# A change to a kernel

A Trainium2 kernel in raw Bass. Each change is traced through the code before it is run; then its result is given, and at the end why.

## The inputs

From the reference program:

~~~python
D_MODEL = 1024
BATCH = 1
SEQ = 512
DEPTH = 2
GRID_W = 64
CTX_LEN = 256
N_MIXERS = 2
N_CONV_LAYERS = (DEPTH + 1) // 2
N_ATTN_LAYERS = DEPTH // 2
CONV_WIDTH = 31
HEAD_DIM = 64
N_HEADS = D_MODEL // HEAD_DIM
N_KV_HEADS = N_HEADS // 4
GQA_GROUP = N_HEADS // N_KV_HEADS
QKV_DIM = (N_HEADS + 2 * N_KV_HEADS) * HEAD_DIM
WINDOW = 128
BLOCK = 128
ROPE_BASE = 10000.0
D_FF = 2816
FFN_CONV_WIDTH = 3
EPS = 1e-6
NEG = -1e30
DEPTH_2 = 1
MEM_LEN = 256
RMS_EPS = 1e-6
F_GROUPS = 8
F_GROUP_DIM = 64
F_WIDTH = F_GROUPS * F_GROUP_DIM
MLA_HEADS = 8
QK_NOPE_DIM = 64
QK_ROPE_DIM = 32
V_HEAD_DIM = 64
Q_LORA_RANK = 384
KV_LORA_RANK = 256
ROPE_THETA = 10000.0
Q_BLOCK = 128
MLA_OUT = MLA_HEADS * V_HEAD_DIM
MIX_WIDTH = F_WIDTH + MLA_OUT
IN_WIDTH = F_WIDTH + Q_LORA_RANK + KV_LORA_RANK + QK_ROPE_DIM
IN_SPLITS = (F_WIDTH, F_WIDTH + Q_LORA_RANK, F_WIDTH + Q_LORA_RANK + KV_LORA_RANK)
MEM_HEADS = 4
MEM_HEAD_DIM = D_MODEL // MEM_HEADS
N_EXPERTS = 16
CAPACITY_FACTOR = 2
def setup_inputs(seed=0):
    out = dict(first_inputs(seed))
    for name, value in second_inputs(seed + 1).items():
        if name != "x":
            out[name + "_2"] = value
    return out
def setup_inputs(seed=0):
    import zlib
    import numpy as np
    out = dict(_drawn_inputs(seed))
    spreads = {}
    factors = {'norm1_g': 3.033,
     'conv_b_pw1': 7.6,
     'conv_b_dw': 4.733,
     'conv_ln_g': 2.764,
     'conv_ln_b': 7.015,
     'conv_b_pw2': 5.133,
     'attn_sink': 64.0,
     'ffn_b_dw': 3.63,
     'g_mix_2': 4.56,
     'g_q_lat_2': 8.0,
     'g_kv_lat_2': 8.0,
     'g_mem_q_2': 8.0,
     'g_mem_kv_2': 8.0,
     'g_ffn_2': 4.058,
     'g_final_2': 8.017}
    for name, (base, spread) in spreads.items():
        noise = np.random.default_rng([zlib.crc32(name.encode()), seed]).standard_normal(out[name].shape)
        drawn = base * np.exp(spread * noise) if base else spread * noise
        out[name] = jnp.asarray(drawn.astype(out[name].dtype))
    for name, factor in factors.items():
        out[name] = (out[name] * factor).astype(out[name].dtype)
    return out
~~~

## The kernel

This version passes the check below. Parts that the changes do not touch are left out, as marked.

~~~python
import collections
import math
from contextlib import contextmanager
import numpy as np
import concourse.bass as bass
from concourse import mybir
F32 = mybir.dt.float32
F32R = mybir.dt.float32r
I32 = mybir.dt.int32
ACT = mybir.ActivationFunctionType
ALU = mybir.AluOpType
AX = mybir.AxisListType
P = 128
D = 1024
KD = D // P
HALF_K = KD // 2
LAT, CTX = 512, 256
TOK = LAT + CTX
# ... lines 19 to 21 left out
LAT_AT, CTX_AT = PAD, PAD + LAT + 2 * PAD
# ... lines 23 to 29 left out
HEADS, KV_HEADS, HEAD_DIM = 16, 4, 64
# ... lines 31 to 33 left out
RAWS, SPLITS = 4, 2
# ... lines 35 to 41 left out
LATENT, BOTH, CONTEXT = [(0, LAT)], [(0, LAT), (LAT, TOK)], [(LAT, TOK)]
# ... lines 43 to 81 left out
        self.expert_landed = [nc_sem(f"expert_landed{i}") for i in range(N_SLOTS)]
        first = self.expert_landed[-1].num + 1
        self.banks = [first, first + STAGE_SEMS]
# ... lines 85 to 87 left out
        self.small_end = base + 8192
        at = self.small_end
        self.X = self.at("X", [P, KD, TOK], F32, at)
# ... lines 91 to 116 left out
    def at(self, name, shape, dtype, offset):
        size = 4 * math.prod(shape[1:])
        assert offset % 32 == 0 and offset + size <= self.top, (name, offset, size, self.top)
        return self.nc.alloc_sbuf_tensor_at(name, shape, dtype, offset=offset)
# ... lines 121 to 125 left out
    def use_table_of(self, act, function):
        act.activation(self.WARM[:, self.warmed:self.warmed + 1], self.EPSC[:], function)
        self.warmed += 1
    def region(self, start, end):
        return Region(self, start, end)
# ... lines 131 to 150 left out
        self.prog, self.at_, self.end = prog, (start + 31) // 32 * 32, end
    def take(self, name, shape, dtype=F32):
        t = self.prog.at(f"{name}_{self.prog.stage_no}", shape, dtype, self.at_)
        self.at_ += (4 * math.prod(shape[1:]) + 31) // 32 * 32
        assert self.at_ <= self.end, (name, self.at_ - self.end)
        return t
def f32(ap):
    return ap.bitcast(F32)
# ... lines 159 to 176 left out
    to, u = ahead(g, i, s, RAWS)
    if to is None:
        return
    slot = (g.base + s) % RAWS
# ... lines 181 to 183 left out
    to, _ = ahead(g, i, s, SPLITS)
    if to is None:
        return
    at = g.base + s + SPLITS
# ... lines 188 to 192 left out
    to, _ = ahead(g, i, s, SPLITS)
    if to is None:
        return
    at = g.base + s + SPLITS
# ... lines 197 to 213 left out
def multiply(prog, pe, g, i, s, xh, xl, segments, psum_free, before=0, ready=None):
    slot = (g.base + s) % SPLITS
    pe.wait_ge(prog.weights_lo, g.base + 4 * i + s + 1)
    pe.wait_ge(psum_free, before + 4 * i + s + 1)
    to = (before + s) % 4
    last = None
# ... lines 220 to 229 left out
def multiply_all(prog, pe, g, xh, xl, segments, psum_free, ready, wait=lambda i, s: None, before=0):
# ... lines 231 to 252 left out
def multiply_first(prog, pe, g, xh, xl, segments, psum_free, ready, wait=lambda i, s: None, before=0):
# ... lines 254 to 269 left out
    prog.first_ring = prog.at("ADAW_0", [P, ADA_RING, 4 * 512], F32, prog.arena + 45536)
# ... lines 271 to 275 left out
    loaded, consts, silu = prog.sem("loaded"), prog.sem("consts"), prog.sem("silu")
# ... lines 277 to 301 left out
    def __init__(self, prog, first, end, ring, rows, products=None, turned_at=None, sem=None, landed=None, begun=0):
        self.prog, self.first, self.rounds, self.begun = prog, first, end - first, begun
        self.slots, self.rows = ring, rows
# ... lines 305 to 313 left out
        slot = (n - self.begun) % self.n_slots
# ... lines 315 to 337 left out
        at = 32 * (self.first + i)
# ... lines 339 to 349 left out
        prog = self.prog
# ... lines 351 to 375 left out
    at = 0
# ... lines 377 to 382 left out
    at = 0
# ... lines 384 to 387 left out
def sum_blocks(prog, pe, sums, x, segments, start, stop):
    for rows, _, cols, a, b in blocks(segments):
        last = pe.matmul(sums[rows, cols], prog.ONES[:, 0:32], x(a, b), start=start, stop=stop)
    return last
def spread_blocks(prog, pe, wide, narrow, segments):
    for rows, cols, _, a, b in blocks(segments):
        pick = prog.IDENT[:, rows.start:rows.start + 1].to_broadcast([P, P])
        last = pe.matmul(wide[:, a:b], pick, narrow[:, cols], start=True, stop=True)
# ... lines 396 to 399 left out
    def __init__(self, prog, gain, shift, segments, reg=None):
        self.prog, self.gain, self.shift, self.segments = prog, gain, shift, segments
# ... lines 402 to 409 left out
        self.mean = prog.PS[:, 2, :]
        self.squared, self.summed, self.root = prog.sem("squared"), prog.sem("summed"), prog.sem("root")
# ... lines 412 to 424 left out
        for to, of in narrow_parts(self.segments):
# ... lines 426 to 468 left out
        self.prog, self.sq, self.total = prog, squares, total
        prog.squares = total
        self.tok = total.shape[-1]
        self.squared, self.added = prog.sem("x_squared"), prog.sem("x_added")
# ... lines 473 to 516 left out
def conv_tap(prog, dve, steps, chunk, tap, others=0):
# ... lines 518 to 525 left out
def gated_convolution(prog, g, before):
    with prog.block("pw1") as block:
        before = before(prog.region(prog.arena, prog.arena + 26624))
# ... lines 529 to 531 left out
        prog.convolved = lambda k: C[:, k, :] if k < DVE_CHUNKS else V[:, k, 0:CLEN]
        sig = reg.take("SIG", [P, 2, TOK])
        rows = prog.at("ADAR_2", [P, 512], F32, prog.small_end + 24576)
# ... lines 535 to 540 left out
        psum_free, sigmoid, gated, padded = prog.sem("psum_free"), prog.sem("sigmoid"), prog.sem("gated"), prog.sem("pad")
# ... lines 542 to 626 left out
        def _(dve):
# ... lines 628 to 638 left out
            def step(i, s):
# ... lines 640 to 643 left out
                for t, a, b, at in pieces(BOTH):
                    to = (LAT_AT, CTX_AT)[t] + a - BOTH[t][0]
# ... lines 646 to 718 left out
class LayerNormSilu:
    def __init__(self, prog):
        self.prog = prog
# ... lines 722 to 726 left out
        rows = reg.take("ADAR", [P, 512])
        self.ada = Ada(prog, 3, 4, prog.late_ring, rows, [prog.PS[:, 2, 0:512]], prog.PS[:, 0, 0:192], landed=prog.ada_landed)
        self.spans = [(0, LAT, CLAT), (LAT, TOK, CCTX)]
        self.mean, self.rstd = prog.PS[:, 2, 0:TOK], prog.PS[:, 3, 0:TOK]
        self.mean_sum, self.var = prog.PS[:, 0, :], prog.PS[:, 1, :]
        self.summed, self.centred, self.squared = prog.sem("summed"), prog.sem("centred"), prog.sem("squared")
# ... lines 733 to 737 left out
    def on_scalar(self, act):
        act.wait_ge(self.summed, 1)
        for to, of in narrow_parts(BOTH):
# ... lines 741 to 750 left out
        for to, of in narrow_parts(BOTH):
            ins = act.activation(self.narrow[:, 1, to], self.var[:, of], ACT.Sqrt, bias=self.prog.EPSC[:, 0:1])
        ins.then_inc(self.root, 1)
        for k in range(KD):
# ... lines 755 to 757 left out
            act.activation(self.full[:, k % 2, :], self.tmp[:, k % 2, :], ACT.Silu, bias=self.prog.prm("ln_b", k),
                           scale=self.prog.prm("ln_g", k)).then_inc(self.act_full, 1)
# ... lines 760 to 902 left out
def conv_ffn(prog, ups, downs, layer, segments, gate, before, follow=None, totals=None):
    tok = segments[-1][1]
    with prog.block("ffn") as block:
# ... lines 906 to 910 left out
        centre, silu, tap = ([prog.sem(f"{n}{grp}") for grp in range(2)] for n in ("centre", "silu", "tap"))
        hidden, hid_hi, hid_lo = ([prog.sem(f"{n}{grp}") for grp in range(2)] for n in ("hidden", "hid_hi", "hid_lo"))
# ... lines 913 to 915 left out
        after = follow and follow(psum_free, 2 * per)
# ... lines 917 to 941 left out
        def _(act):
            def up(grp, i, s):
# ... lines 944 to 948 left out
                act.activation(like_made(Y[:, s, :], segments), made(prog, (at + s) % 4, segments), ACT.Identity, bias=coef(grp, i, s, 3),
                               scale=coef(grp, i, s, 1)).then_inc(centre[grp], 1)
# ... lines 951 to 971 left out
        def _(dve):
# ... lines 973 to 995 left out
            def down(grp, i, s):
                g, at = downs[grp], first(grp, True)
                u = 4 * i + s
                ends = grp == 1 and squares is not None and u == g.n - 1
# ... lines 1000 to 1056 left out
def window_qkv(prog, g, before):
    with prog.block("qkv") as block:
# ... lines 1059 to 1064 left out
        prog.MASKS = reg.take("MASKS", [P, 2, 5 * BLOCK])
# ... lines 1066 to 1070 left out
        rows = late.take("ADAR", [P, 512])
# ... lines 1072 to 1144 left out
        def _(act):
            norm.on_scalar(act)
            ada.keep_round(act, 0)
            for u in range(g.n):
# ... lines 1149 to 1151 left out
                act.activation(like_made(dest(u), segments(u)), made(prog, u % 4, segments(u)), ACT.Copy,
                               scale=-HEAD_DIM ** -0.5 if u in (2, 3) else 1.0).then_inc(psum_free, 1)
# ... lines 1154 to 1199 left out
def window_attention(prog, reg, psum_free, kept, loaded, roped, sined, ada):
# ... lines 1201 to 1250 left out
        for h, rows in enumerate(halves):
            pe.matmul(PS[:, h, CTX:2 * CTX], prog.QT[rows, t, b * BLOCK:(b + 1) * BLOCK],
                      prog.KT[rows, t // 4, LAT:TOK], start=True, stop=True)
        for h, rows in enumerate(halves):
# ... lines 1255 to 1258 left out
    def transposes(pe, n, some, first=0):
# ... lines 1260 to 1264 left out
        for g, group in enumerate(some, first):
# ... lines 1266 to 1268 left out
            for c in group:
                for h in range(2):
                    to = at % 2 * 512 + (2 * (c - group[0]) + h) * P
# ... lines 1272 to 1369 left out
QK = NOPE + ROPE
Q_RANK, KV_RANK = 384, 256
MEM_HEADS, MEM_DIM = 4, 256
EXPERTS, CAPACITY = 16, 64
# ... lines 1374 to 1376 left out
def mixing_input(prog, w_in, q_up, kv_up, psum_free, base):
# ... lines 1378 to 1384 left out
    prog.mix_end = reg.at_
# ... lines 1386 to 1391 left out
    NARROW = reg.take("NARROW", [P, 2, LAT // 4])
    KRAW = reg.take("KRAW", [P, LAT])
    Y = prog.Y = prog.region(prog.mix_end, prog.top).take("YF", [P, 4, 2, 4, P])
    SQ = prog.region(prog.mix_end + 9 * LAT * 4, prog.top).take("SQ5", [P, 5, LAT])
# ... lines 1396 to 1416 left out
    scale = -QK ** -0.5
# ... lines 1418 to 1423 left out
    squared, summed, root5 = prog.sem("squared5"), prog.sem("summed5"), prog.sem("root5")
# ... lines 1425 to 1446 left out
    X, XNH, XNL = prog.X, prog.XNH, prog.XNL
# ... lines 1448 to 1577 left out
    def on_scalar(act):
# ... lines 1579 to 1584 left out
        def keep_fourier(f):
            act.wait_ge(f_made, f + 1)
            t, half = f // 2, f % 2
# ... lines 1588 to 1593 left out
        for v, (g, u) in enumerate(units_of):
# ... lines 1595 to 1609 left out
            if v >= first_q:
                act.wait_ge(prog.unit_done, g.base + u + 1)
                act.wait_ge(psum_free, kept(v - 1))
                to, by = dest(v)
# ... lines 1614 to 1644 left out
    def on_vector(dve):
# ... lines 1646 to 1673 left out
        def rope(r):
            _, to, _, bank = roped[r]
# ... lines 1676 to 1696 left out
        def invert_roots():
            dve.wait_ge(first_root, 1)
            mean = Steps(dve, narrow)
# ... lines 1700 to 1708 left out
        def keep_input(v):
            to, by = dest(v)
# ... lines 1711 to 1751 left out
def latent_attention(prog):
    with prog.block("mla") as block:
# ... lines 1754 to 1765 left out
        banks = [PS[:, 2, 0:512], PS[:, 2, 512:1024]]
# ... lines 1767 to 1776 left out
        def rows(i):
            return slice(64 * (i % 2), 64 * (i % 2) + 64)
        @block.tensor
        def _(pe):
# ... lines 1781 to 1796 left out
            def fourier(c):
                to = (banks + outs)[c]
# ... lines 1799 to 1810 left out
            def transpose(n, i):
                pe.wait_ge(exped, 4 * n + i + 1)
                bank_free(i, n)
                for c in range(LAT // P):
                    last = pe.transpose(banks[i % 2][:, c * P:(c + 1) * P], T[n % 2][:, i, c * P:(c + 1) * P], prog.IDENT[:])
                last.then_inc(turned, 1)
# ... lines 1817 to 1862 left out
        def _(dve):
# ... lines 1864 to 1890 left out
            for c in range(4):
                dve.wait_ge(z_hi, c + 1)
                dve.tensor_tensor(prog.XNL[:, c, 0:LAT], (banks + outs)[c].rearrange("p (r m) -> p m r", r=4),
                                  f32(prog.XNH[:, c, 0:LAT]), ALU.subtract).then_inc(z_lo, 1)
# ... lines 1895 to 1908 left out
        def _(act):
# ... lines 1910 to 1915 left out
            def copy(n, i):
                act.wait_ge(turned, 4 * n + i + 1)
                act.activation(PT[n % 2][:, i, :], banks[i % 2], ACT.Copy).then_inc(copied, 1)
            def keep_factors(g):
                for pair in range(2):
# ... lines 1921 to 1923 left out
                    act.activation(WIDE[:, pair, :], banks[pair], ACT.Copy).then_inc(wide_kept, 1)
# ... lines 1925 to 1929 left out
            for c in range(2):
                act.wait_ge(transformed, c + 1)
                act.activation(prog.XNH[:, c, 0:LAT], banks[c].rearrange("p (r m) -> p m r", r=4), ACT.Copy).then_inc(z_hi, 1)
# ... lines 1933 to 1947 left out
def memory_inputs(prog, gemms):
    with prog.block("mem_in") as block:
        reg = prog.region(prog.arena, prog.top)
        QM, KM = reg.take("QM", [P, KD, LAT]), reg.take("KM", [P, KD, CTX])
        VF, VT = reg.take("VF", [P, 2, CTX]), reg.take("VT", [P, KD, CTX // P, P])
# ... lines 1953 to 1956 left out
        SQ, ACC, ROOT = reg.take("SQ", [P, KD, LAT]), reg.take("ACC", [P, LAT]), reg.take("ROOT", [P, LAT // 4])
        SQM, ACCM, ROOTM = reg.take("SQM", [P, KD, CTX]), reg.take("ACCM", [P, CTX]), reg.take("ROOTM", [P, CTX // 4])
        PS, XNH, XNL = prog.PS, prog.XNH, prog.XNL
# ... lines 1960 to 1964 left out
        order = [gemms[n] for n in ("w_out", "memk", "memv", "memq")]
# ... lines 1966 to 1968 left out
        squared, gathered, summed, root = prog.sem("squared"), prog.sem("gathered"), prog.sem("summed"), prog.sem("root")
# ... lines 1970 to 1988 left out
        def _(pe):
# ... lines 1990 to 2030 left out
            for v, (n, g, u) in enumerate(units_of):
# ... lines 2032 to 2037 left out
                if v == 2:
                    pe.wait_ge(gathered_m, KD - 1)
                    sum_blocks(prog, pe, sums, lambda a, b: ACCM[:, a:b], MEM, True, True).then_inc(summed_m, 1)
# ... lines 2041 to 2043 left out
                if v == first[1] + 1:
                    pe.wait_ge(gathered, KD - 1)
                    pe.wait_ge(root_m, 1)
                    sum_blocks(prog, pe, sums, lambda a, b: ACC[:, a:b], LATENT, True, True).then_inc(summed, 1)
                if v == first[1] + 3:
                    pe.wait_ge(inverted, 1)
                    spread_blocks(prog, pe, rstd, ROOT, LATENT).then_inc(spread, 1)
# ... lines 2051 to 2060 left out
        def _(act):
            def square_memory(k):
                act.activation(SQM[:, k, :], memory(prog.X, k), ACT.Square).then_inc(squared_m, 1)
# ... lines 2064 to 2068 left out
            for v, (n, g, u) in enumerate(units_of):
# ... lines 2070 to 2075 left out
                if v == 2:
                    act.wait_ge(summed_m, 1)
                    act.activation(ROOTM[:], sums[:, 0:CTX // 4], ACT.Sqrt, bias=prog.EPSC[:, 0:1]).then_inc(root_m, 1)
# ... lines 2079 to 2082 left out
                if n == 0:
                    act.wait_ge(psum_free, kept(v))
                    act.activation(SQ[:, u, :], prog.X[:, u, 0:LAT], ACT.Square).then_inc(squared, 1)
# ... lines 2086 to 2088 left out
                to, width, by = ((KM[:, u, :], CTX, -MEM_DIM ** -0.5), (VF[:, u % 2, :], CTX, 1.0), (QM[:, u, :], LAT, 1.0))[n - 1]
                act.activation(to, PS[:, v % 4, 0:width], ACT.Copy, scale=by).then_inc(psum_free, 1)
# ... lines 2091 to 2096 left out
                if v == first[1] + 1:
                    act.wait_ge(summed, 1)
                    act.activation(ROOT[:], sums, ACT.Sqrt, bias=prog.EPSC[:, 0:1]).then_inc(root, 1)
                if first[1] + 4 <= v < first[1] + 4 + KD:
                    k = v - first[1] - 4
                    act.wait_ge(scaled, k + 1)
                    act.activation(XNH[:, k, 0:LAT], SQ[:, k, :], ACT.Copy).then_inc(hi, 1)
# ... lines 2104 to 2113 left out
        def _(dve):
            def gather(acc, sq, k, done, ready):
                dve.wait_ge(ready, k + 1)
                if k >= 2:
                    dve.wait_ge(done, k - 1)
                dve.tensor_tensor(acc[:], sq[:, 0, :] if k == 1 else acc[:], sq[:, k, :], ALU.add).then_inc(done, 1)
# ... lines 2120 to 2131 left out
            def keep_lo(h):
                for d in range(DIMS):
                    dve.wait_ge(out_hi, DIMS * h + d + 1)
                    dve.tensor_tensor(XNL[:, DIMS * h + d, 0:LAT], out(h, d), f32(XNH[:, DIMS * h + d, 0:LAT]),
                                      ALU.subtract).then_inc(out_free, 1)
            def low(k):
                dve.wait_ge(hi, k + 1)
                dve.tensor_tensor(XNL[:, k, 0:LAT], SQ[:, k, :], f32(XNH[:, k, 0:LAT]), ALU.subtract).then_inc(lo, 1)
            for v, (n, g, u) in enumerate(units_of):
# ... lines 2141 to 2143 left out
                if n == 0:
                    dve.wait_ge(prog.unit_done, g.base + u + 1)
                    dve.tensor_tensor(prog.X[:, u, 0:LAT], PS[:, v % 4, 0:LAT], prog.X[:, u, 0:LAT], ALU.add).then_inc(psum_free, 1)
# ... lines 2147 to 2157 left out
                if 4 <= v < first[1]:
                    for k in (2 * v - 8, 2 * v - 7):
                        dve.wait_ge(hi_m, k + 1)
                        dve.tensor_tensor(memory(XNL, k), SQM[:, k, :], f32(memory(XNH, k)), ALU.subtract).then_inc(lo_m, 1)
# ... lines 2162 to 2190 left out
UNIT = 2 * D
GROUP, GROUPS = 4, EXPERTS // 4
KEPT_ROWS = 2 * GROUP
# ... lines 2194 to 2197 left out
def ring_slots(units):
    slots, before, use = [], [], []
    last, count = {}, collections.Counter()
# ... lines 2201 to 2209 left out
        last[slot] = g
    return slots, before, use
class Moe:
    def __init__(self, prog):
        at = prog.small_end + 24576
        self.XS = prog.at("XS", [P, KEPT_ROWS, KD, CAPACITY], F32, at)
        half = GROUP * KD * CAPACITY * 4
# ... lines 2217 to 2224 left out
        self.RANKS = kept.take("RANKS", [P, LAT], F32R)
        self.PICK = kept.take("PICKR", [P, EXPERTS], F32R)
        self.GATE_HI = kept.take("GATEHI", [P, LAT], F32R)
        self.GATE_LO = kept.take("GATELO", [P, LAT], F32R)
# ... lines 2229 to 2238 left out
        self.half = [lambda c, t=t: t[:, c * 512:(c + 1) * 512] for t in early]
        self.half += [lambda c: prog.X[:, 2 * c:2 * c + 2, LAT:TOK]]
        self.half += [lambda c, t=t: t[:, c * 512:(c + 1) * 512] for t in others]
        self.slots, self.before, self.use = ring_slots(UNITS)
def memory_output(prog, g):
    moe = prog.moe
    with prog.block("router") as block:
        reg = prog.region(moe.unsplit, moe.scratch_end)
        NT = LAT // P
        X, HTH, HTL, RG = prog.X, moe.HTH, moe.HTL, moe.R
# ... lines 2249 to 2254 left out
        squared, summed, meant = prog.sem("squared"), prog.sem("summed"), prog.sem("meant")
        root, inverted, step = prog.sem("root"), prog.sem("inverted"), prog.sem("step")
        logitsT, logits_kept, logits = prog.sem("logitsT"), prog.sem("logits_kept"), prog.sem("logits")
        exped, probs, rows, rows_kept = (prog.sem(n) for n in ("exped", "probs", "rows", "rows_kept"))
        turned, scaled, hT_hi, hT_lo = (prog.sem(n) for n in ("turned", "scaled", "hT_hi", "hT_lo"))
        slots, slot_turned, gate_hi = (prog.sem(n) for n in ("slots", "sturned", "gate_hi"))
# ... lines 2261 to 2266 left out
        def _(sp):
            sp.dma_start(moe.R[:], prog.dram["router"]).then_inc(landed, 16)
            sp.dma_start(moe.IOTA[:], prog.dram["iota"]).then_inc(landed, 16)
# ... lines 2270 to 2279 left out
            sp.wait_ge(summed, KD - 1)
# ... lines 2281 to 2283 left out
        def _(pe):
# ... lines 2285 to 2291 left out
            def turn(n):
                if n >= 4:
                    pe.wait_ge(scaled, n - 3)
                t, h = blocks_of[n]
                for k in range(4):
                    last = pe.transpose(spot(n)[:, k * P:(k + 1) * P], X[:, 4 * h + k, t * P:(t + 1) * P], prog.IDENT[:])
                last.then_inc(turned, 1)
# ... lines 2299 to 2304 left out
            pe.wait_ge(summed, KD - 1)
# ... lines 2306 to 2317 left out
            last.then_inc(rows, 1)
            for n in range(2, len(blocks_of)):
                turn(n)
            pe.wait_ge(slots, 1)
# ... lines 2322 to 2325 left out
        def _(act):
            def keep_turned(n):
# ... lines 2328 to 2331 left out
                act.activation(T[:, n % 2, :], spot(n), ACT.Copy, scale=RSTD[:, t:t + 1]).then_inc(scaled, 1)
# ... lines 2333 to 2335 left out
            for u in range(g.n):
                split_hi_ahead(prog, act, g, u // 4, u % 4)
                act.wait_ge(psum_free, 4 + u + 1)
                if u >= 2:
                    act.wait_ge(summed, max(u - 2, 1))
                act.activation(SQX[:, u % 2, :], X[:, u, 0:LAT], ACT.Square).then_inc(squared, 1)
# ... lines 2342 to 2344 left out
            act.activation(RSTD[:], upper(1)[:, 0:NT], ACT.Sqrt, bias=prog.EPSC[:, 0:1]).then_inc(root, 1)
# ... lines 2346 to 2350 left out
            act.wait_ge(rows, 1)
# ... lines 2352 to 2355 left out
            act.activation(moe.GATE_HI[E, :], PS[E, 1, 0:LAT], ACT.Copy).then_inc(gate_hi, 1)
# ... lines 2357 to 2359 left out
        def _(pool):
            for n, (t, h) in enumerate(blocks_of):
                pool.wait_ge(hT_hi, n + 1)
                to = slice(h * 512, (h + 1) * 512)
                pool.tensor_tensor(HTL[:, t, to], T[:, n % 2, :], f32(HTH[:, t, to]), ALU.subtract).then_inc(hT_lo, 1)
        @block.vector
        def _(dve):
# ... lines 2367 to 2370 left out
            def add_square(k):
                dve.wait_ge(squared, k + 1)
                if k >= 2:
                    dve.wait_ge(summed, k - 1)
                dve.tensor_tensor(SUMX[:], SQX[:, 0, :] if k == 1 else SUMX[:], SQX[:, k % 2, :], ALU.add).then_inc(summed, 1)
            dve.wait_ge(landed, 32)
            dve.tensor_tensor(RG[:, :, E], RG[:, :, E], gain[:, :, 0:1].to_broadcast([P, KD, EXPERTS]), ALU.mult).then_inc(gained, 1)
            for u in range(g.n):
                split_lo_ahead(prog, dve, g, u // 4, u % 4)
                dve.wait_ge(prog.unit_done, g.base + u + 1)
                dve.tensor_tensor(X[:, u, 0:LAT], PS[:, u % 4, 0:LAT], X[:, u, 0:LAT], ALU.add).then_inc(psum_free, 1)
# ... lines 2382 to 2388 left out
            pl = PS[:, 0, 0:NT * EXPERTS].rearrange("p (t e) -> p t e", e=EXPERTS)
            wide = lambda s: s.unsqueeze(2).to_broadcast([P, NT, EXPERTS])
            then(dve.tensor_tensor(L[:], pl, wide(RSTD[:]), ALU.mult))
            then(dve.reduce_max(stats[:, 0, :], L[:], AX.X))
            then(dve.tensor_tensor(L[:], L[:], wide(stats[:, 0, :]), ALU.subtract))
            dve.wait_ge(exped, 1)
            then(dve.reduce_sum(stats[:, 0, :], L[:], AX.X))
# ... lines 2396 to 2398 left out
            for _ in range(CAPACITY // 8):
                then(dve.max(TOP[E, :], WORK[E, :]))
                then(dve.match_replace(WORK[E, :], TOP[E, :], WORK[E, :], -1.0))
            then(dve.tensor_scalar(SEL[E, :], WORK[E, :], 0.0, None, ALU.is_lt))
            then(dve.tensor_tensor_scan(RANK[E, :], SEL[E, :], SEL[E, :], 0.0, ALU.add, ALU.max))
            dve.tensor_tensor(WORK[E, :], RANK[E, :], SEL[E, :], ALU.mult).then_inc(slots, 1)
            dve.tensor_tensor(moe.RANKS[E, :], RANK[E, :], SEL[E, :], ALU.mult)
            dve.wait_ge(gate_hi, 1)
            dve.tensor_tensor(moe.GATE_LO[E, :], PS[E, 1, 0:LAT], f32(moe.GATE_HI[E, :]), ALU.subtract)
PART = 4
# ... lines 2409 to 2420 stand in the diff
    if len(moe.whole[slot].shape) == 3:
        src = src.rearrange("p (a b) -> p a b", b=TOK - LAT)
    sp.dma_start(moe.whole[slot], src).then_inc(prog.expert_landed[slot], 16)
def experts(prog, last_gain, out):
    moe = prog.moe
    with prog.block("moe") as block:
        reg = prog.region(moe.scratch, moe.scratch_end)
        YH, YL = reg.take("YH", [P, 512], F32R), reg.take("YL", [P, 512], F32R)
        ST = reg.take("ST", [P, 2, LAT], F32R)
        A, B = reg.take("A", [P, 512]), reg.take("B", [P, 512])
        spare = prog.region(moe.spare, moe.spare_end)
        HT = spare.take("HT", [P, HALF_K, 2, CAPACITY])
        SIL = spare.take("SIL", [P, HALF_K, 2, CAPACITY])
        prod, gate = spare.take("PROD", [P, LAT]), spare.take("GATE", [P, 2])
        XS, X, NT = moe.XS, prog.X, LAT // P
# ... lines 2436 to 2439 left out
        banks = lambda n: prog.PS[:, :, :].rearrange("p s (h t) -> p (s h) t", h=2)[:, n:n + 2, :]
        A_PS, B_PS, AT_PS, BT_PS, Y_PS = (bank(n) for n in (0, 7, 1, 2, 3))
        PAIRS_PS = (banks(4), banks(6), banks(4), banks(6))
        spots = gather_spots()
        G_PS = [bank(4)[:, 0:GROUP * CAPACITY], bank(5)[:, 0:GROUP * CAPACITY]]
        def rows_of(grp, k):
            return XS[:, grp % 2 * GROUP:(grp % 2 + 1) * GROUP, k, :], G_PS[k % 2].rearrange("p (e s) -> p e s", s=CAPACITY)
        done, hot, gated, ranked = prog.sem("done"), prog.sem("hot"), prog.sem("gated"), prog.sem("ranked")
# ... lines 2448 to 2456 stand in the diff
        def _(sp):
            for g in range(N_SLOTS, UNITS):
                sp.wait_ge(done, moe.before[g] + 1)
                load_unit(prog, sp, g)
            for k in range(0, KD, 2):
                sp.wait_ge(rescaled, k + 2)
                sp.dma_start(out[:, k:k + 2, :], X[:, k:k + 2, 0:LAT]).then_inc(stored, 16)
            sp.wait_ge(stored, 16 * KD // 2)
        @block.tensor
        def _(pe):
            def unit(g, j, x, ps):
                slot = moe.slots[g]
                pe.wait_ge(prog.expert_landed[slot], 16 * moe.use[g])
                for n in range(2):
                    k = 2 * j + n
                    for half in range(2):
# ... lines 2473 to 2478 stand in the diff
                if KD * grp + k >= 2:
                    pe.wait_ge(rows_kept[k % 2], (KD * grp + k) // 2)
                for t in range(NT):
                    for n, src in enumerate((moe.HTH, moe.HTL)):
                        last = pe.matmul(G_PS[k % 2], src[:, t, k * P:(k + 1) * P],
                                         moe.S[:, t, grp % 2 * GROUP * CAPACITY:(grp % 2 + 1) * GROUP * CAPACITY],
                                         start=(t == 0 and n == 0), stop=(t == NT - 1 and n == 1))
                last.then_inc(gathered, 1)
            def turn(x, ps, ready):
                for c in range(HALF_K):
                    last = pe.transpose(ps[:, c * P:(c + 1) * P], x[:, c * P:(c + 1) * P], prog.IDENT[:])
                last.then_inc(ready, 1)
            def scatter(e, pair):
                if pair == 0:
                    pe.wait_ge(hot, e + 1)
                    pe.wait_ge(y_lo, e + 1)
                if pair >= 2:
                    pe.wait_ge(added, 4 * e + pair - 1)
                for n, y in enumerate((YH, YL)):
                    for half in range(2):
                        rows = slice(64 * half, 64 * half + 64)
                        last = pe.matmul(PAIRS_PS[pair][:, half, :], y[rows, pair * P:(pair + 1) * P], ST[rows, e % 2, :],
                                         start=(n == 0), stop=(n == 1))
                last.then_inc(scattered, 1)
# ... lines 2503 to 2509 stand in the diff
                if (e, j) in spots:
                    gathers.append(spots[e, j])
                    gather(*gathers[-1])
            def rows_ready():
                for by in range(2):
                    pe.wait_ge(rows_kept[by], sum(k % 2 == by for _, k in gathers))
            for k in range(KD):
                gather(0, k)
# ... lines 2518 to 2524 stand in the diff
                    unit(first_up(e) + j, j, lambda k: XS[:, e % KEPT_ROWS, k, :], B_PS)
                    if j == 1:
                        pe.wait_ge(a_kept, e + 1)
                        if e >= 1:
# ... lines 2529 to 2564 stand in the diff
        @block.scalar
        def _(act):
            def keep_rows(grp, k):
                if k % 2 == 0:
                    act.wait_ge(gathered, KD * grp + k + 1)
                    to, ps = rows_of(grp, k)
                    act.activation(to, ps, ACT.Copy, scale=gain[:, k, 0:1]).then_inc(rows_kept[0], 1)
            def keep_here(e, js):
                for j in js:
                    if (e, j) in spots:
                        keep_rows(*spots[e, j])
            for k in range(0, KD, 2):
# ... lines 2577 to 2603 stand in the diff
        def _(dve):
            def add(e, pair):
                dve.wait_ge(scattered, 4 * e + pair + 1)
                x = X[:, :, 0:LAT].rearrange("p (h c) t -> p c h t", h=2)[:, pair, :, :]
                dve.tensor_tensor(x, PAIRS_PS[pair], x, ALU.add).then_inc(added, 1)
            def mark(grp):
                for t in range(NT):
                    cols = slice(grp % 2 * GROUP * CAPACITY, (grp % 2 + 1) * GROUP * CAPACITY)
                    dve.tensor_tensor(moe.S[:, t, cols].rearrange("p (e s) -> p e s", s=CAPACITY),
                                      moe.IOTA[:].unsqueeze(1).to_broadcast([P, GROUP, CAPACITY]),
                                      moe.SLOT_T[:, t, grp * GROUP:(grp + 1) * GROUP].unsqueeze(2).to_broadcast([P, GROUP, CAPACITY]),
                                      ALU.is_equal).then_inc(one_hot, 1)
            def keep_rows(grp, k):
                if k % 2 == 1:
                    dve.wait_ge(gathered, KD * grp + k + 1)
                    to, ps = rows_of(grp, k)
                    dve.tensor_scalar(to, ps, gain[:, k, 0:1], None, ALU.mult).then_inc(rows_kept[1], 1)
            def keep_here(e, js):
                for j in js:
                    if (e, j) in spots:
                        keep_rows(*spots[e, j])
            mark(0)
# ... lines 2626 to 2655 stand in the diff
            for k in range(KD):
                dve.scalar_tensor_tensor(X[:, k, 0:LAT], X[:, k, 0:LAT], last_gain[:, k:k + 1], rstd, ALU.mult,
                                         ALU.mult).then_inc(rescaled, 1)
def build(nc, dram, out):
    prog = Program(nc, dram)
    gemms = {n: Gemm(n, dram[n], k) for n, k in GEMMS}
    order = list(gemms.values())
    for a, b in zip(order, order[1:]):
# ... lines 2664 to 2669 left out
    prog.moe = Moe(prog)
    stages = []
    add = lambda name, f: stages.append((name, f))
# ... lines 2673 to 2723 left out
def layouts(x, c, ctx, c_ctx, ada_w, ada_b, norm1_g, norm2_g, final_g, conv_w_pw1, conv_b_pw1, conv_w_dw, conv_b_dw,
# ... lines 2725 to 2768 left out
    wq, wkv = w_q_up_2[0].reshape(Q_RANK, MLA_HEADS, QK), w_kv_up_2[0].reshape(KV_RANK, MLA_HEADS, NOPE + V_DIM)
    in_rows = [4 * g + i for g in range(MLA_HEADS // 4) for i in (0, 2, 1, 3)]
    a["q_up"] = units(np.concatenate([wq[:, in_rows, NOPE:].reshape(Q_RANK, -1), wq[:, :, :NOPE].reshape(Q_RANK, -1)], axis=1))
    a["kv_up"] = units(np.concatenate([wkv[:, :, :NOPE].reshape(KV_RANK, -1), wkv[:, :, NOPE:].reshape(KV_RANK, -1)], axis=1))
# ... lines 2773 to 2775 left out
    turn = np.outer(n[:P], n) % LAT * (2 * np.pi / LAT)
    dft = np.stack([np.cos(turn), -np.sin(turn)], axis=1) / np.sqrt(LAT)
    a["dft"] = dft.reshape(P, 2, P, 4).transpose(0, 3, 1, 2).astype(np.float32)
    turn = np.outer(n[:64], n[:64]) % 64 * (2 * np.pi / 64)
    a["group_dft"] = np.stack([np.kron(np.eye(2), np.cos(turn)), np.kron(np.eye(2), np.sin(turn))], axis=1).astype(np.float32) / 8
    a["w_fourier"] = np.zeros((P, 4, P), np.float32)
    for grp in range(8):
        h = grp % 2 * 64
        a["w_fourier"][h:h + 64, grp // 2, h:h + 64] = w_fourier_2[0][grp]
    a["rot_rope"] = rotation(P, 0, ROPE // 2)
    a["positions"] = np.tile(positions_2, (P, 1))
    a["router"] = np.zeros((P, KD, P), np.float32)
# ... lines 2788 to 2797 stand in the diff
    prm["g_q"], prm["g_kv"], prm["final_2"] = columns(g_q_lat_2[0]), columns(g_kv_lat_2[0]), columns(g_final_2)
    freq = np.float32(1) / np.float32(10000.0) ** (np.arange(0, ROPE, 2, dtype=np.float32) / np.float32(ROPE))
    prm["freq"] = np.tile(freq, P // len(freq))[:, None]
    prm["slot"] = (np.arange(P) % CAPACITY + 1.0)[:, None]
    prm["pick"] = np.zeros((P, 8), np.float32)
    for j in range(4):
        for t in range(2):
            prm["pick"][32 * j + t, 2 * j + t] = 1.0
# ... lines 2806 to 2808 left out
        at, n = PARAMS[name]
# ... lines 2810 to 2822 left out
~~~

## The check

Each version is built for the chip and then run in the instruction-level simulator with its race detector on. The run must end, and the outputs must be finite and agree with the reference within bounds. A version can fail by a data race, a semaphore race, a deadlock, NaN or inf, wrong values, a read of memory that it has not written, or a refusal by the build. The simulator fills memory that was never written with NaN and refuses most reads of bytes that still belong to an earlier tile. The race detector takes semaphore waits and drains, with what follows from them, as order. Queue order serves between TensorE's matmuls and transposes, except in the row-tile case below; on another engine it does not order a compute instruction's write after an earlier compute instruction's read, whatever the distance. It also counts as data races, when nothing orders them, two engines on one PSUM bank and 32-partition quadrant, reads included; two matmuls from different row tiles of one tiling mode into one bank and quadrant; and two Pool instructions in which different Q7 cores both read or both write the same 16 partitions, the cores being counted from each operand's start partition. A wait on an engine's compute instruction covers its earlier compute instructions. Most reads of SBUF or PSUM bytes last written under another tensor's name are refused, padding included.

## Change 1, to the kernel above

~~~diff
--- before.py
+++ after.py
@@ -2409,12 +2409,13 @@
 ROUND = 3 * PART
 UNITS = PART * 3 * EXPERTS
 LAST_E = EXPERTS - 1
+PRIOR_E = LAST_E - 1
 def first_up(e):
-    return PART + ROUND * e
+    return PART + ROUND * e if e < LAST_E else first_gate(e) + PART
 def first_gate(e):
     return 0 if e == 0 else 2 * PART + ROUND * (e - 1)
 def first_down(e):
-    return 3 * PART + ROUND * e if e < LAST_E else 2 * PART + ROUND * e
+    return 3 * PART + ROUND * e if e < PRIOR_E else first_up(LAST_E) + PART * (e - PRIOR_E + 1)
 def load_unit(prog, sp, g):
     moe = prog.moe
     slot, src = moe.slots[g], prog.dram["experts"][g]
@@ -2448,9 +2449,15 @@
         a_kept, b_kept, a_turned, b_turned = (prog.sem(n) for n in ("a_kept", "b_kept", "a_turned", "b_turned"))
         silu, hidden, y_hi, y_lo = (prog.sem(n) for n in ("silu", "hidden", "y_hi", "y_lo"))
         scattered, added = prog.sem("scattered"), prog.sem("added")
-        SQ = prog.at("SQF", [P, 4, 2, LAT], F32, prog.small_end + 24576)
-        NARROW = prog.at("NARROWF", [P, LAT // 4], F32, prog.small_end + 24576 + 16 * LAT * 2)
+        ends = prog.region(prog.small_end + 24576, prog.small_end + 24576 + 16384)
+        HT_LAST = ends.take("HTLAST", [P, HALF_K, 2, CAPACITY])
+        YH_LAST, YL_LAST = ends.take("YHLAST", [P, 512], F32R), ends.take("YLLAST", [P, 512], F32R)
+        SQ = ends.take("SQF", [P, 2, 2, LAT])
+        NARROW = ends.take("NARROWF", [P, LAT // 4])
         mean, rstd = A_PS[:, 0:LAT // 4], AT_PS
+        LAST_Y_PS = (A_PS, Y_PS, A_PS, Y_PS)
+        LAST_PAIRS_PS = (banks(4), banks(6), banks(1), banks(4))
+        last_gate = gate[:, LAST_E % 2:LAST_E % 2 + 1]
         squared, summed, root = prog.sem("squared"), prog.sem("summed"), prog.sem("root")
         inverted, spread, rescaled, stored = prog.sem("inverted"), prog.sem("spread"), prog.sem("rescaled"), prog.sem("stored")
         @block.sync
@@ -2473,6 +2480,28 @@
                         last = pe.matmul(ps[64 * half:64 * half + 64, :], x(k), moe.half[slot](2 * n + half),
                                          start=(k == 0), stop=(k == KD - 1))
                 last.then_inc(done, 1)
+            def last_down(pair):
+                slot = moe.slots[first_down(LAST_E) + pair]
+                pe.wait_ge(prog.expert_landed[slot], 16 * moe.use[first_down(LAST_E) + pair])
+                for k in range(KD):
+                    for half in range(2):
+                        at = 2 * k + half
+                        last = pe.matmul(LAST_Y_PS[pair][64 * half:64 * half + 64, pair * P:(pair + 1) * P],
+                                         HT_LAST[:, k % HALF_K, k // HALF_K, :],
+                                         moe.half[slot](at // 4)[:, at % 4 * P:(at % 4 + 1) * P], start=(k == 0), stop=(k == KD - 1))
+                last.then_inc(done, 1)
+            def scatter_two(pair, e, y_hl):
+                for n, y in enumerate(y_hl):
+                    for half in range(2):
+                        rows = slice(64 * half, 64 * half + 64)
+                        last = pe.matmul(LAST_PAIRS_PS[pair][:, half, :], y[rows, pair * P:(pair + 1) * P], ST[rows, e % 2, :],
+                                         start=(e == PRIOR_E and n == 0), stop=(e == LAST_E and n == 1))
+                return last
+            def rank_rows(e):
+                pick = moe.PICK[0:EXPERTS, e:e + 1].to_broadcast([EXPERTS, P])
+                pe.matmul(AT_PS, pick, moe.RANKS[0:EXPERTS, :], start=True, stop=True)
+                pe.matmul(BT_PS, pick, moe.GATE_HI[0:EXPERTS, :], start=True, stop=False)
+                pe.matmul(BT_PS, pick, moe.GATE_LO[0:EXPERTS, :], start=False, stop=True).then_inc(ranked, 1)
             def gather(grp, k):
                 if k < 2:
                     pe.wait_ge(one_hot, NT * (grp + 1))
@@ -2503,7 +2532,7 @@
             def sum_pair(pair):
                 pe.wait_ge(squared, pair + 1)
                 for c in range(2):
-                    last = sum_blocks(prog, pe, mean, lambda a, b: SQ[:, pair, c, a:b], LATENT, pair == 0 and c == 0, pair == 3 and c == 1)
+                    last = sum_blocks(prog, pe, mean, lambda a, b: SQ[:, pair % 2, c, a:b], LATENT, pair == 0 and c == 0, pair == 3 and c == 1)
                 last.then_inc(summed, 1)
             gathers = [(0, k) for k in range(KD)]
             def gather_here(e, j):
@@ -2518,7 +2547,7 @@
             rows_ready()
             for j in range(PART):
                 unit(first_gate(0) + j, j, lambda k: XS[:, 0, k, :], A_PS)
-            for e in range(EXPERTS):
+            for e in range(LAST_E):
                 if e >= 2:
                     pe.wait_ge(added, 4 * (e - 1))
                 for j in range(PART):
@@ -2529,36 +2558,58 @@
                             pe.wait_ge(gated, e)
                         turn(A, AT_PS, a_turned)
                     gather_here(e, j)
-                if e < LAST_E:
+                for j in range(PART):
+                    unit(first_gate(e + 1) + j, j, lambda k: XS[:, (e + 1) % KEPT_ROWS, k, :], A_PS)
+                    if j == 1:
+                        pe.wait_ge(b_kept, e + 1)
+                        turn(B, BT_PS, b_turned)
+                    gather_here(e, PART + j)
+                rows_ready()
+                if e == PRIOR_E:
                     for j in range(PART):
-                        unit(first_gate(e + 1) + j, j, lambda k: XS[:, (e + 1) % KEPT_ROWS, k, :], A_PS)
+                        unit(first_up(LAST_E) + j, j, lambda k: XS[:, LAST_E % KEPT_ROWS, k, :], B_PS)
                         if j == 1:
-                            pe.wait_ge(b_kept, e + 1)
-                            turn(B, BT_PS, b_turned)
-                        gather_here(e, PART + j)
-                else:
-                    pe.wait_ge(b_kept, e + 1)
-                    turn(B, BT_PS, b_turned)
-                rows_ready()
+                            pe.wait_ge(a_kept, LAST_E + 1)
+                            pe.wait_ge(silu, e + 1)
+                            turn(A, AT_PS, a_turned)
+                    pe.wait_ge(b_kept, LAST_E + 1)
+                    pe.wait_ge(silu, LAST_E + 1)
                 if e >= 1:
                     scatter(e - 1, 0)
                     scatter(e - 1, 1)
                 pe.wait_ge(hidden, e + 1)
-                pick = moe.PICK[0:EXPERTS, e:e + 1].to_broadcast([EXPERTS, P])
-                pe.matmul(AT_PS, pick, moe.RANKS[0:EXPERTS, :], start=True, stop=True)
-                pe.matmul(BT_PS, pick, moe.GATE_HI[0:EXPERTS, :], start=True, stop=False)
-                pe.matmul(BT_PS, pick, moe.GATE_LO[0:EXPERTS, :], start=False, stop=True).then_inc(ranked, 1)
+                rank_rows(e)
                 if e >= 1:
                     pe.wait_ge(y_lo, e)
                 for j in range(PART):
                     unit(first_down(e) + j, j, lambda k: HT[:, k % HALF_K, k // HALF_K, :], Y_PS)
                     if e >= 1 and j in (1, 2):
                         scatter(e - 1, 1 + j)
+                    if e == PRIOR_E and j == 2:
+                        pe.wait_ge(gated, e + 1)
+                        turn(B, BT_PS, b_turned)
+            pe.wait_ge(hidden, LAST_E + 1)
+            rank_rows(LAST_E)
             for pair in range(4):
-                scatter(LAST_E, pair)
-                if pair >= 2:
-                    sum_pair(pair - 2)
-            for pair in range(2, 4):
+                last_down(pair)
+                if pair == 0:
+                    pe.wait_ge(y_lo, LAST_E)
+                    pe.wait_ge(added, 4 * PRIOR_E - 1)
+                elif pair == 1:
+                    pe.wait_ge(added, 4 * PRIOR_E)
+                elif pair == 2:
+                    pe.wait_ge(gated, LAST_E + 1)
+                else:
+                    pe.wait_ge(added, 4 * PRIOR_E + 1)
+                scatter_two(pair, PRIOR_E, (YH, YL))
+                if pair >= 1:
+                    pe.wait_ge(hot, LAST_E + 1)
+                    pe.wait_ge(y_lo, LAST_E + pair)
+                    scatter_two(pair - 1, LAST_E, (YH_LAST, YL_LAST)).then_inc(scattered, 1)
+            sum_pair(0)
+            pe.wait_ge(y_lo, LAST_E + 4)
+            scatter_two(3, LAST_E, (YH_LAST, YL_LAST)).then_inc(scattered, 1)
+            for pair in range(1, 4):
                 sum_pair(pair)
             pe.wait_ge(inverted, 1)
             spread_blocks(prog, pe, rstd, NARROW, LATENT).then_inc(spread, 1)
@@ -2577,27 +2628,44 @@
                 keep_rows(0, k)
             act.wait_ge(done, PART)
             act.activation(A[:], A_PS, ACT.Copy).then_inc(a_kept, 1)
-            for e in range(EXPERTS):
-                keep_here(e, range(0, 1))
+            def silu_of(e):
                 act.wait_ge(a_turned, e + 1)
                 act.activation(SIL[:].rearrange("p c h s -> p (c h s)"), AT_PS, ACT.Silu).then_inc(silu, 1)
+            for e in range(LAST_E):
+                keep_here(e, range(0, 1))
+                silu_of(e)
                 keep_here(e, range(1, PART))
                 act.wait_ge(done, first_up(e) + PART)
                 act.activation(B[:], B_PS, ACT.Copy).then_inc(b_kept, 1)
                 keep_here(e, range(PART, KD))
-                if e < LAST_E:
-                    act.wait_ge(done, first_gate(e + 1) + PART)
-                    act.activation(A[:], A_PS, ACT.Copy).then_inc(a_kept, 1)
+                act.wait_ge(done, first_gate(e + 1) + PART)
+                act.activation(A[:], A_PS, ACT.Copy).then_inc(a_kept, 1)
+                if e == PRIOR_E:
+                    act.wait_ge(hidden, e + 1)
+                    silu_of(LAST_E)
+                    prog.use_table_of(act, ACT.Sqrt)
+                    act.wait_ge(done, first_up(LAST_E) + PART)
+                    act.activation(B[:], B_PS, ACT.Copy).then_inc(b_kept, 1)
                 act.wait_ge(done, first_down(e) + PART)
                 if e >= 1:
                     act.wait_ge(scattered, 4 * e)
                 act.wait_ge(gated, e + 1)
                 act.activation(YH[:], Y_PS, ACT.Copy, scale=gate[:, e % 2:e % 2 + 1]).then_inc(y_hi, 1)
-            prog.use_table_of(act, ACT.Sqrt)
+            def square(pair):
+                act.wait_ge(added, 4 * PRIOR_E + pair + 1)
+                if pair >= 2:
+                    act.wait_ge(summed, pair - 1)
+                act.activation(SQ[:, pair % 2, :, :], X[:, :, 0:LAT].rearrange("p (h c) t -> p c h t", h=2)[:, pair, :, :],
+                               ACT.Square).then_inc(squared, 1)
+            act.wait_ge(gated, LAST_E + 1)
             for pair in range(4):
-                act.wait_ge(added, 4 * LAST_E + pair + 1)
-                act.activation(SQ[:, pair, :, :], X[:, :, 0:LAT].rearrange("p (h c) t -> p c h t", h=2)[:, pair, :, :],
-                               ACT.Square).then_inc(squared, 1)
+                cols = slice(pair * P, (pair + 1) * P)
+                act.wait_ge(done, first_down(LAST_E) + pair + 1)
+                act.activation(YH_LAST[:, cols], LAST_Y_PS[pair][:, cols], ACT.Copy, scale=last_gate).then_inc(y_hi, 1)
+                if pair == 3:
+                    square(0)
+            for pair in range(1, 4):
+                square(pair)
             act.wait_ge(summed, 4)
             act.activation(NARROW[:], mean, ACT.Sqrt, bias=prog.EPSC[:, 0:1]).then_inc(root, 1)
         @block.vector
@@ -2626,30 +2694,49 @@
             for k in range(1, KD, 2):
                 keep_rows(0, k)
             mark(1)
-            for e in range(EXPERTS):
-                keep_here(e, range(PART + 1))
+            def hide(e, to):
                 dve.wait_ge(b_turned, e + 1)
                 dve.wait_ge(silu, e + 1)
-                dve.tensor_tensor(HT[:].rearrange("p c h s -> p (c h s)"), BT_PS, SIL[:].rearrange("p c h s -> p (c h s)"),
+                dve.tensor_tensor(to[:].rearrange("p c h s -> p (c h s)"), BT_PS, SIL[:].rearrange("p c h s -> p (c h s)"),
                                   ALU.mult).then_inc(hidden, 1)
-                keep_here(e, range(PART + 1, KD))
-                if e >= 1:
-                    for pair in range(2):
-                        add(e - 1, pair)
+            def slots_and_gate(e):
                 dve.wait_ge(ranked, e + 1)
                 dve.tensor_scalar(ST[:, e % 2, :], AT_PS, prog.prm("slot"), None, ALU.is_equal).then_inc(hot, 1)
                 dve.wait_ge(hot, e + 1)
                 dve.tensor_tensor_reduce(prod[:], f32(ST[:, e % 2, :]), BT_PS, 1.0, 0.0, ALU.mult, ALU.add,
                                          gate[:, e % 2:e % 2 + 1]).then_inc(gated, 1)
+            def keep_low(e):
+                dve.wait_ge(y_hi, e + 1)
+                dve.scalar_tensor_tensor(YL[:], Y_PS, gate[:, e % 2:e % 2 + 1], f32(YH[:]), ALU.mult, ALU.subtract).then_inc(y_lo, 1)
+            for e in range(LAST_E):
+                keep_here(e, range(PART + 1))
+                hide(e, HT)
+                keep_here(e, range(PART + 1, KD))
                 if e >= 1:
-                    for pair in range(2, 4):
+                    for pair in range(2):
                         add(e - 1, pair)
+                slots_and_gate(e)
+                if e >= 1:
+                    add(e - 1, 2)
+                    if e == PRIOR_E:
+                        hide(LAST_E, HT_LAST)
+                    add(e - 1, 3)
                 if e % GROUP == GROUP - 1 and e // GROUP + 2 < GROUPS:
                     mark(e // GROUP + 2)
-                dve.wait_ge(y_hi, e + 1)
-                dve.scalar_tensor_tensor(YL[:], Y_PS, gate[:, e % 2:e % 2 + 1], f32(YH[:]), ALU.mult, ALU.subtract).then_inc(y_lo, 1)
+                keep_low(e)
+            def add_two(pair):
+                dve.wait_ge(scattered, 4 * PRIOR_E + pair + 1)
+                x = X[:, :, 0:LAT].rearrange("p (h c) t -> p c h t", h=2)[:, pair, :, :]
+                dve.tensor_tensor(x, LAST_PAIRS_PS[pair], x, ALU.add).then_inc(added, 1)
+            slots_and_gate(LAST_E)
             for pair in range(4):
-                add(LAST_E, pair)
+                cols = slice(pair * P, (pair + 1) * P)
+                dve.wait_ge(y_hi, LAST_E + pair + 1)
+                dve.scalar_tensor_tensor(YL_LAST[:, cols], LAST_Y_PS[pair][:, cols], last_gate, f32(YH_LAST[:, cols]),
+                                         ALU.mult, ALU.subtract).then_inc(y_lo, 1)
+                if pair >= 1:
+                    add_two(pair - 1)
+            add_two(3)
             dve.wait_ge(root, 1)
             dve.reciprocal(NARROW[:], NARROW[:]).then_inc(inverted, 1)
             dve.wait_ge(spread, 1)
@@ -2788,10 +2875,13 @@
     a["router"][:, :, :EXPERTS] = w_router_2[0].reshape(KD, P, EXPERTS).transpose(1, 0, 2)
     a["iota"] = np.tile(np.arange(1, CAPACITY + 1, dtype=np.float32), (P, 1))
     w = np.stack([w_exp_gate_2[0], w_exp_up_2[0], w_exp_down_2[0]], axis=1)
+    last = w[-1, 2].reshape(KD, P, 2, 4, P).transpose(3, 1, 0, 2, 4).reshape(PART, P, UNIT)
     w = w.reshape(EXPERTS, 3, PART, 2, P, D).transpose(0, 1, 2, 4, 3, 5).reshape(EXPERTS, 3, PART, P, UNIT)
+    w[-1, 2] = last
     order = [(0, 0)]
-    for e in range(EXPERTS):
-        order += [(e, 1), (e + 1, 0), (e, 2)] if e + 1 < EXPERTS else [(e, 1), (e, 2)]
+    for e in range(LAST_E):
+        order += [(e, 1), (e + 1, 0)] + ([(LAST_E, 1)] if e == PRIOR_E else []) + [(e, 2)]
+    order += [(LAST_E, 2)]
     a["experts"] = np.concatenate([w[e, part] for e, part in order])
     for name, v, w in (("g_mix", g_mix_2, g_mix_2), ("g_mem", g_mem_q_2, g_mem_kv_2), ("g_ffn", g_ffn_2, g_ffn_2)):
         prm[name] = both(columns(v[0]), columns(w[0]))
~~~

### Trace

Step 1. Hunks in order.
- Unit numbering: `PRIOR_E`, `first_up`, `first_down`; expert 15's up units move before expert 14's down units.
- Tiles: `ends` region over XS with `HT_LAST`, `YH_LAST`, `YL_LAST`, a two-slot `SQ`, `NARROW`; `LAST_Y_PS` on banks 0/3, `LAST_PAIRS_PS` on 4-5, 6-7, 1-2, 4-5.
- PE helpers `last_down`, `scatter_two`, `rank_rows`; `sum_pair` uses `pair % 2`.
- PE loop to `LAST_E`, the early up(15), the paired tail.
- Scalar: `silu_of`, early B copy, `square`, four column copies.
- Vector: `hide`, `slots_and_gate`, `keep_low`, `add_two`.
- Host: expert 15's down layout and the order of units.

Step 2. Do the unit numbers match the issue order? up(14)=172, gate(15)=176, up(15)=180, down(14)=184, down(15)=188, end 192. down(13)=168. PE issues exactly this order, each unit incrementing `done` once. The host list gives (14,1), (15,0), (15,1), (14,2), (15,2). They agree.

Step 3. Is the new weight layout right? `reshape(KD, P, 2, 4, P).transpose(3, 1, 0, 2, 4)` yields (pair, p, k, half, col). In a row, block `at = 2 * k + half` starts at 128·at; `half[slot](at // 4)` gives 512 columns and `at % 4` the block. For at=0, 7, 15: chunks 0, 1, 3 and blocks 0, 3, 3. Output channel is half·512+pair·128, matching `y[rows, pair*P...]` and X channels pair and pair+4. `last` is built before `w` is rebound, and the transposed reshape copies it.

Step 4. One slot is three-dimensional: `prog.X[:, 2 * c:2 * c + 2, LAT:TOK]`. Its second dim is 2, so `[:, at % 4 * P:...]` would not select 128 weights. Do units 188 to 191 ever take that slot? The assignment body of `ring_slots` and the slot count are left out. No printed line shows that it happens, and none excludes it. This stays an open risk.

Step 5. Space and aliasing of `ends`: 2048+2048+2048+8192+512 = 14848 of 16384. XS slots are 2048 bytes each. `HT_LAST` covers slot 0 (expert 8), YH/YL slots 1 and 2 (experts 9, 10), SQ slots 3 to 6 (11 to 14), NARROW the start of slot 7 (expert 15). hide(15) writes after b_turned 16, long after expert 8. SQ is first written after `done` 192, so the reads for expert 14 are over; NARROW comes later still. The bytes that each read of a new tile covers are written before it.

Step 6. e=14 on PE. Start: added ≥52 frees bank 7 from scatter(12,3). Up(14), gate(15), with b_kept 15 met before turn B. Up(15) overwrites bank 7 after that wait. At j=1: a_kept 16 and silu 15, then turn A into bank 1; expert 14's silu has read it. Scalar reaches a_kept 16 after done 180, then waits hidden 15, supplied by hide(14) from b_turned 15 and silu 15. It runs silu(15), then waits done 184 and copies B. PE next waits b_kept 16 and silu 16. No actor waits on a later one.

SIL is rewritten after hidden 15; B is rewritten after b_turned 15, implied by hidden 15. Bank 7 is clear before scatter(13,1), and bank 1 before rank_rows(14).

Step 7. Down(14): y_lo 14, then units. scatter(13,2) wants added 53; scatter(13,3) wants 54. Then gated 15 and turn B into bank 2. Vector order is hide(14), add(13,0), add(13,1), slots_and_gate(14), add(13,2), hide(15), add(13,3). Could hide(15) deadlock? It wants b_turned 16, which needs added 54 and gated 15, both earlier on Vector. It proceeds. Scalar's YH waits done 188, scattered 56 and gated 15, all available; keep_low(14) has y_hi 15.

Step 8. rank_rows(15) follows hidden 16 and gated 15, so banks 1 and 2 have no reader. ST half 1 is rewritten after add(13,3) saw scattered 56, so scatter(13) no longer reads it. Gate column 1 was last read before y_lo 14 on both engines.

Step 9. Tail by pair.
- pair 0: last_down writes bank 0 (a_kept 16 held), done 189; y_lo 15, added 55; expert 14's product starts on banks 4-5, freed by add(13,2).
- pair 1: bank 3, cols 128:256, after y_lo 15; added 56 frees 6-7. Then hot 16, y_lo 16, and expert 15 accumulates on 4-5, scattered 57.
- pair 2: bank 0 again; y_lo 16 means both readers of pair 0 finished. gated 16 frees banks 1-2. y_lo 17, scattered 58.
- pair 3: bank 3 after y_lo 17; added 57 means add_two(0) released 4-5. y_lo 18, scattered 59.
- after sum_pair(0): y_lo 19, scattered 60.

Vector adds pair−1 after keeping pair, so added 57 needs y_hi 17 and scattered 57 only. No cycle appears.

Step 10. Does a start flag clear an open group? Under the Trainium skill's page on PSUM, `first_mm` clears a whole bank over the quadrants written. Open groups sit in 4-5, 6-7 and 1-2; between a pair's two halves only banks 3 or 0 and another pair's banks are started. Banks 4-5 restart for pair 3 only after pair 0 was added. Each bank gets one row tile: half 0 on the lower, half 1 on the upper.

Step 11. Scalar against Vector on one bank: YH_LAST(2) on bank 0 waits done 191, which follows y_lo 16; YH_LAST(3) on bank 3 waits done 192, after y_lo 17; YH_LAST(1) waits done 190, after y_lo 15. All ordered. `y_hi` goes 15, then 16 to 19, matching `LAST_E + pair + 1`.

Step 12. Squares: square(0) wants added 57 and comes after YH_LAST(3). sum_pair(0) writes bank 0 after y_lo 18, so the pair 2 columns are consumed. square(2) waits summed 1 and square(3) summed 2, so SQ's two slots are reused safely. The mean keeps its start at (0,0) and stop at (3,1), and no bank 0 start comes between. rstd on bank 1 is written after inverted, which follows add_two(2).

Step 13. X read after write on Vector: add_two(0) reads what add(13,0) wrote. PE waited added 56 before scattered 57, and Vector waits scattered 57, so a semaphore chain orders them. The operands are legal: one PSUM tensor input each, with the scalar in SBUF.

Step 14. Weighing. The counts, banks and aliases close. The riskiest new access that closes is bank 0 being rewritten by last_down(2), closed by `pe.wait_ge(y_lo, LAST_E + pair)` at pair 1. The only unclosed point is the three-dimensional slot of step 4, which printed lines do not place under units 188 to 191; if it were there, a build refusal would be likeliest. The forecast is a pass.

Verdict before the run: it passes the check (chance of passing: 76 in 100).

### Result

The version passed the check. It also gave the right result on a Trainium2 chip.

## Why change 1 passed

A near version deadlocked:

~~~text
DeadlockException: Deadlock detected!
simulate(): machine quiescent with 57 timeline(s) still parked — deadlock:
  core 0 I-16864: parked on SemWait { wait: SyncWait { sync_type: semaphore, id: 154, ant_name: Some("rescaled_10"), wait_mode: sem_ge_imm, wait_value: Some(2), wait_reg: None }, receive_overhead_ns: 0 }
  core 0 I-18707: parked on SemWait { wait: SyncWait { sync_type: semaphore, id: 148, ant_name: Some("added_10"), wait_mode: sem_ge_imm, wait_value: Some(59), wait_reg: None }, receive_overhead_ns: 29 }
[cut]
~~~

From that version to this one:

~~~diff
--- before.py
+++ after.py
@@ -2595,11 +2595,11 @@
                 if pair == 0:
                     pe.wait_ge(y_lo, LAST_E)
-                    pe.wait_ge(added, 4 * LAST_E - 1)
+                    pe.wait_ge(added, 4 * PRIOR_E - 1)
                 elif pair == 1:
-                    pe.wait_ge(added, 4 * LAST_E)
+                    pe.wait_ge(added, 4 * PRIOR_E)
                 elif pair == 2:
                     pe.wait_ge(gated, LAST_E + 1)
                 else:
-                    pe.wait_ge(added, 4 * LAST_E + 1)
+                    pe.wait_ge(added, 4 * PRIOR_E + 1)
                 scatter_two(pair, PRIOR_E, (YH, YL))
                 if pair >= 1:
@@ -2653,5 +2653,5 @@
                 act.activation(YH[:], Y_PS, ACT.Copy, scale=gate[:, e % 2:e % 2 + 1]).then_inc(y_hi, 1)
             def square(pair):
-                act.wait_ge(added, 4 * LAST_E + pair + 1)
+                act.wait_ge(added, 4 * PRIOR_E + pair + 1)
                 if pair >= 2:
                     act.wait_ge(summed, pair - 1)
@@ -2726,5 +2726,5 @@
                 keep_low(e)
             def add_two(pair):
-                dve.wait_ge(scattered, 4 * LAST_E + pair + 1)
+                dve.wait_ge(scattered, 4 * PRIOR_E + pair + 1)
                 x = X[:, :, 0:LAT].rearrange("p (h c) t -> p c h t", h=2)[:, pair, :, :]
                 dve.tensor_tensor(x, LAST_PAIRS_PS[pair], x, ALU.add).then_inc(added, 1)
~~~

The easiest place to break is the semaphore arithmetic of the paired tail. Vector now calls `add` only for experts 0 to 13, so `added` stands at 4 · 14 = 56 before `add_two`, and at 60 at the end. `scattered` has the same counts. `PRIOR_E` is 14, so the PE waits for 55, 56 and 57 are the counts after `add(13, 2)`, `add(13, 3)` and `add_two(0)`. They free banks 4-5, then 6-7, then 4-5 again. `add_two` waits for `scattered` 57 to 60, and `square` for `added` 57 to 60.

The near version used `LAST_E`. At pair 0 its PE wait was 4 · 15 - 1 = 59, while only 56 increments can precede expert 14's paired scatter. The increments beyond 56 come from `add_two`, which needs that scatter. Its own wait was for `scattered` 61, above the total of 60. The message names `added_10` with value 59, which matches the pair 0 wait. The park on `rescaled_10` at 2 is the output store, downstream of it.

The deciding rule comes from the code: a wait must be met by increments that do not depend on it. `pe.wait_ge(added, 4 * PRIOR_E - 1)` obeys it.

The trace in hindsight. The forecast was right. Step 9 decided it, with `added` 55, 56 and 57 placed against their producers and `scattered` running 57 to 60; steps 6 and 7 supply the counts before it, such as 53 and 54 for expert 13's scatters. Step 4 rested on the left-out slot assignment, and step 14 guessed a refusal from it; the pass shows that whatever slots those units take serve the 128-column slices in this build.

To carry over. When a loop's last iterations are merged into one tail, recount each semaphore's total before and after the tail, and check every tail wait against increments that can happen before it.
